# A change to a kernel

A Trainium2 kernel in Tile for eight cores. Each change is traced through the code before it is run; then its result is given, and at the end why.

## The inputs

From the reference program:

~~~python
D_MODEL = 2048
BATCH = 1
SEQ = 512
DEPTH = 2
N_MIXERS = 2
NORM_EPS = 1e-6
ATT_HEADS = 16
ATT_HEAD_DIM = 128
ATT_WIDTH = ATT_HEADS * ATT_HEAD_DIM
IDX_HEADS = 16
IDX_HEAD_DIM = 64
TOPK_MAX = 256
Q_BLOCK = 128
A_IN = 4 * ATT_WIDTH + IDX_HEADS * IDX_HEAD_DIM + IDX_HEAD_DIM + IDX_HEADS
REL_BUCKETS = 32
REL_MAX_DIST = 128
SSM_EXPAND = 2
SSM_INNER = SSM_EXPAND * D_MODEL
SSM_HEAD_DIM = 64
SSM_HEADS = SSM_INNER // SSM_HEAD_DIM
SSM_GROUPS = 8
SSM_STATE = 128
SSM_CONV = 4
SSM_CHUNK = 128
SSM_CONV_CH = SSM_INNER + 2 * SSM_GROUPS * SSM_STATE
B_IN = SSM_INNER + SSM_CONV_CH + SSM_HEADS
N_A_LAYERS = (DEPTH + N_MIXERS - 1) // N_MIXERS
N_B_LAYERS = DEPTH // N_MIXERS
kernel_name = "hybrid_dsa_ssd_interleaved"
_drawn_inputs = setup_float32
def setup_float32(seed: int = 0) -> dict:
    key = jax.random.key(0)
    ks = jax.random.split(key, 16)
    f32 = jnp.float32
    x = jax.random.normal(ks[0], (BATCH, SEQ, D_MODEL), f32)
    norm_w = 1.0 + 0.02 * jax.random.normal(ks[1], (DEPTH, D_MODEL), f32)
    a_w_in = jax.random.normal(ks[2], (N_A_LAYERS, D_MODEL, A_IN), f32) * D_MODEL ** -0.5
    a_w_out = jax.random.normal(ks[3], (N_A_LAYERS, ATT_WIDTH, D_MODEL), f32) * ATT_WIDTH ** -0.5
    rel_bias = 0.5 * jax.random.normal(ks[4], (REL_BUCKETS, ATT_HEADS), f32)
    b_w_in = jax.random.normal(ks[5], (N_B_LAYERS, D_MODEL, B_IN), f32) * D_MODEL ** -0.5
    b_conv_w = jax.random.normal(ks[6], (N_B_LAYERS, SSM_CONV, SSM_CONV_CH), f32) * SSM_CONV ** -0.5
    b_conv_b = 0.01 * jax.random.normal(ks[7], (N_B_LAYERS, SSM_CONV_CH), f32)
    dt0 = jnp.exp(jax.random.uniform(ks[8], (N_B_LAYERS, SSM_HEADS), f32,
                                     math.log(1e-3), math.log(1e-1)))
    b_dt_bias = dt0 + jnp.log(-jnp.expm1(-dt0))
    b_a_log = jnp.log(jax.random.uniform(ks[9], (N_B_LAYERS, SSM_HEADS), f32, 1.0, 16.0))
    b_d = 1.0 + 0.1 * jax.random.normal(ks[10], (N_B_LAYERS, SSM_HEADS), f32)
    b_norm_w = 1.0 + 0.02 * jax.random.normal(ks[11], (N_B_LAYERS, SSM_INNER), f32)
    b_w_out = jax.random.normal(ks[12], (N_B_LAYERS, SSM_INNER, D_MODEL), f32) * SSM_INNER ** -0.5
    final_norm_w = 1.0 + 0.02 * jax.random.normal(ks[13], (D_MODEL,), f32)
    return {"x": x, "norm_w": norm_w, "a_w_in": a_w_in, "a_w_out": a_w_out, "rel_bias": rel_bias,
            "b_w_in": b_w_in, "b_conv_w": b_conv_w, "b_conv_b": b_conv_b, "b_dt_bias": b_dt_bias,
            "b_a_log": b_a_log, "b_d": b_d, "b_norm_w": b_norm_w, "b_w_out": b_w_out,
            "final_norm_w": final_norm_w}
def setup_float32(seed=0):
    import zlib
    import numpy as np
    out = dict(_drawn_inputs(seed))
    spreads = {}
    factors = {'b_conv_b': 5.589, 'b_norm_w': 4.043, 'final_norm_w': 2.774}
    for name, (base, spread) in spreads.items():
        noise = np.random.default_rng([zlib.crc32(name.encode()), seed]).standard_normal(out[name].shape)
        drawn = base * np.exp(spread * noise) if base else spread * noise
        out[name] = __import__('jax').numpy.asarray(drawn.astype(out[name].dtype))
    for name, factor in factors.items():
        out[name] = (out[name] * factor).astype(out[name].dtype)
    return out
def setup_inputs():
    return {k: jnp.asarray(v).astype(jnp.bfloat16) for k, v in setup_float32(0).items()}
~~~

## The kernel

This version passes the check below. Parts that the changes do not touch are left out, as marked.

~~~python
import math
import numpy as np
import ml_dtypes
from concourse import mybir
import concourse.bass as bass
BF = mybir.dt.bfloat16
F32 = mybir.dt.float32
AF = mybir.ActivationFunctionType
ALU = mybir.AluOpType
AX = mybir.AxisListType
NEG = -1e30
EPS = 1e-6
D = 2048
def input_shard_spec():
    a = ("core_a", "core_b", "hbm")
    return {
        "a_w_out": (None, None, a),
        "b_w_out": (None, None, a),
        "rel_bias": (None, a),
        "b_norm_w": (None, a),
        "b_d": (None, a),
        "b_a_log": (None, a),
        "b_dt_bias": (None, a),
        "final_norm_w": (a,),
    }
class _InOrder:
    def __init__(self, tc, engine):
        self._tc, self._engine, self._last = tc, engine, None
    def __getattr__(self, name):
        fn = getattr(self._engine, name)
        return lambda *args, **kw: self.chain(fn(*args, **kw))
    def chain(self, ins):
        if self._last is not None:
            self._tc.add_manual_dep(
                ins.ins, self._last,
                mybir.DependencyInfo(mybir.DependencyClass.NoSync, mybir.DependencyReason.DATA),
                reason="program order")
        self._last = ins.ins.name
        return ins
# ... lines 40 to 57 left out
def kernel(tc, ins, outs):
    nc = tc.nc
    G = [list(range(8))]
    PE = _InOrder(tc, nc.tensor)
    AC = _InOrder(tc, nc.scalar)
    GP = _InOrder(tc, nc.gpsimd)
    SP = _InOrder(tc, nc.sync)
    VE = _InOrder(tc, nc.vector)
# ... lines 66 to 70 left out
    acs_d = nc.dram_tensor("acs_rows", [4, 1024], F32)
    skew_d = nc.dram_tensor("skew_scratch", [2, 128 * 640], BF)
# ... lines 73 to 75 left out
    def after(ins_from, trig):
        tc.add_manual_dep(
            ins_from.ins, trig.ins.name,
            mybir.DependencyInfo(mybir.DependencyClass.Sync, mybir.DependencyReason.DATA),
            reason="load behind an exchange")
    from contextlib import ExitStack
    st = ExitStack()
    with st:
        P = st.enter_context(tc.sbuf_pool(name="keep", bufs=1))
        PS = st.enter_context(tc.psum_pool(name="psum", bufs=1))
        def acc(name):
            return PS.tile([128, 512], F32, name=name, tag="acc", bufs=4)
        def sm(name):
            return PS.tile([128, 512], F32, name=name, tag="sm", bufs=2)
        def tp(name):
            return PS.tile([128, 1024], BF, name=name, tag="tp", bufs=2)
        def keep(shape, dt, name, bufs=1, tag=None):
            return P.tile(shape, dt, name=name, tag=tag or name, bufs=bufs)
        pa_cm = tc.sbuf_pool(name="phase_a", bufs=1)
        A = pa_cm.__enter__()
        px_cm = tc.sbuf_pool(name="phase_x", bufs=1)
        X = px_cm.__enter__()
        def at(shape, dt, name, tag=None, bufs=1):
            return A.tile(shape, dt, name=name, tag=tag or name, bufs=bufs)
        def xt_(shape, dt, name, tag=None, bufs=1):
            return X.tile(shape, dt, name=name, tag=tag or name, bufs=bufs)
        iq_all = at([128, 8, 64], BF, "iq_all")
        ik_all = at([128, 8, 64], BF, "ik_all")
        mask_all = at([128, 4, 2, 256], BF, "mask_all")
        oA = [keep([128, 8, 258], BF, f"oA{i}") for i in range(4)]
        hA = [keep([128, 8, 258], BF, f"hA{i}") for i in range(4)]
        x_n = [xt_([128, 2048], BF, f"x_n{j}") for j in range(4)]
        cb = keep([128, 320], BF, "cb")
        SP.dma_start(out=cb[:], in_=cb_d[:, :])
        idb, triu, delta = cb[:, 0:128], cb[:, 128:256], cb[:, 256:320]
        nw_r = xt_([16, 128], BF, "nw_r")
        w_iq = xt_([128, 16, 128], BF, "w_iq")
        pid = None
        for hf in range(2):
            for j in range(4):
                SP.dma_start(out=x_n[j][:, hf * 1024:(hf + 1) * 1024], in_=x_d[j * 128:(j + 1) * 128, hf * 1024:(hf + 1) * 1024])
                if hf == 0 and j == 0:
                    SP.dma_start(out=nw_r[:], in_=ins["norm_w"][0].rearrange("(k p) -> k p", p=128))
            if pid is None:
                pid = nc.sync.partition_id()
            SP.dma_start(out=w_iq[:, hf * 8:hf * 8 + 8, :], in_=awi[hf * 1024:(hf + 1) * 1024, bass.ds(pid * 128 + 8192, 128)].rearrange("(k p) c -> p k c", p=128))
        pid_v = nc.vector.partition_id()
        relb = at([33, 2], BF, "relb")
        nc.vector.memset(relb[:], NEG)
        SP.dma_start(out=relb[0:32, :], in_=ins["rel_bias"][:, :])
        onehot = at([33, 640], BF, "onehot")
        SP.dma_start(out=onehot[:], in_=oh_d[:, :])
        w_ikw = at([128, 16, 80], BF, "w_ikw")
        SP.dma_start(out=w_ikw[:], in_=awi[:, 9216:9296].rearrange("(k p) c -> p k c", p=128))
        def wA(name, sec):
            t = at([128, 16, 256], BF, name, tag="wA", bufs=3)
            d = SP.dma_start(out=t[:], in_=awi[:, bass.ds(pid * 256 + sec * 2048, 256)].rearrange("(k p) c -> p k c", p=128))
            return t, d
        w_k, _ = wA("w_k", 1)
        idf = keep([128, 128], F32, "idf")
        SP.dma_start(out=idf[:], in_=eye_d[:, :])
        cau = at([128, 368], F32, "cau")
        SP.dma_start(out=cau[:], in_=cau_d[:, :])
        rw = at([8, 768], BF, "rw")
        GP.memset(rw[:], 0.0)
        cw_d, cbias_d = ins["b_conv_w"][0], ins["b_conv_b"]
        vb = at([128, 16 + 256 + 4], BF, "vb")
        for lo, off, n in ((0, pid * 512, 512), (512, pid * 128 + 4096, 128), (640, pid * 128 + 5120, 128)):
            SP.dma_start(out=rw[0:4, lo:lo + n], in_=cw_d[:, bass.ds(off, n)])
            SP.dma_start(out=rw[4:5, lo:lo + n], in_=cbias_d[:, bass.ds(off, n)])
        SP.dma_start(out=rw[5:6, 0:512], in_=ins["b_norm_w"][:, :])
        SP.dma_start(out=rw[6:7, 0:256], in_=ins["norm_w"][1:2, bass.ds(pid * 256, 256)])
        onesf = keep([128, 128], F32, "onesf")
        GP.memset(onesf[:], 1.0)
        oneb = keep([128, 128], BF, "oneb")
        nc.vector.memset(oneb[:], 1.0)
        mhalf = keep([128, 4], F32, "mhalf")
        GP.memset(mhalf[:], -0.5)
        def rsqrt_cols(ss, n, width, name):
            t = P.tile([128, 4], F32, name=name + "_m", tag="rs_m", bufs=4)
            VE.tensor_scalar(t[:, 0:n], ss, 1.0 / width, EPS, op0=ALU.mult, op1=ALU.add)
            r = P.tile([128, 4], F32, name=name, tag="rs_r", bufs=16)
            GP.tensor_tensor(out=r[:, 0:n], in0=t[:, 0:n], in1=mhalf[:, 0:n], op=ALU.pow)
            return r
        def put_sum(dst, f, src, VE=nc.vector):
            VE.tensor_copy(dst[:, f:f + 1], src)
            VE.tensor_tensor(out=dst[:, f + 1:f + 2], in0=src, in1=dst[:, f:f + 1], op=ALU.subtract)
        def row_of(ps_slice, col, name, pool=None):
            dg = (pool or P).tile([128, 128], F32, name=name, tag="diag", bufs=4 if pool else 2)
            VE.tensor_scalar(dg[:], idf[:], col, None, op0=ALU.mult)
            PE.matmul(ps_slice, lhsT=onesf[:], rhs=dg[:], start=True, stop=True)
        wps = acc("warm_ps")
        for _ in range(10):
            PE.matmul(wps[:].rearrange("p (a b) -> p a b", a=4), lhsT=oneb[:], rhs=oneb[:].unsqueeze(1).to_broadcast([128, 4, 128]), start=True, stop=True)
        nwp = tp("nwp")
        PE.transpose(nwp[:, 0:16], nw_r[:], idb[0:16, 0:16])
# ... lines 172 to 176 left out
        def turn_x(hf, j):
            t = PS.tile([128, 1024], BF, name="xtp", tag="acc" if j % 2 else "tp", bufs=4 if j % 2 else 2)
            for k8 in range(8):
                k = hf * 8 + k8
                PE.transpose(t[:, k8 * 128:(k8 + 1) * 128], x_n[j][:, k * 128:(k + 1) * 128], idb)
            js = slice(j * 128, (j + 1) * 128)
            VE.tensor_tensor(
                out=xT[:, hf * 8:hf * 8 + 5, js], in0=t[:, 0:640].rearrange("p (k t) -> p k t", k=5),
                in1=nw0[:, hf * 8:hf * 8 + 5].unsqueeze(2).to_broadcast([128, 5, 128]), op=ALU.mult)
            for k8 in range(5, 8):
                k = hf * 8 + k8
                AC.activation(xT[:, k, js], t[:, k8 * 128:(k8 + 1) * 128], AF.Copy, scale=nw0[:, k:k + 1])
        def iq_step(k):
            PE.matmul(iq_ps[:], lhsT=w_iq[:, k, :], rhs=xT[:, k, :], start=k == 0, stop=k == 15)
# ... lines 191 to 204 left out
        for j in range(1, 4):
            AC.activation(x_n[j][:], x_n[j][:], AF.Square, accum_out=ss0[:, j:j + 1])
        def send(dst, src, sem, wait=True, **kw):
            inc = cc.remote_dma_broadcast_einops(dst, src, remote_sem=cc.sems[sem], **kw)
            GP.chain(cc.last_trigger)
            if wait:
                cc.wait_inc(cc.sems[sem], inc, acquire=[dst])
            return cc.last_trigger
        st_cc = tc.collective(replica_groups=G, sems=11,
                              shared_outs=[iq_all[:], ik_all[:], mask_all[:]] + [t[:] for t in oA] + [t[:] for t in hA])
        cc = st_cc.__enter__()
# ... lines 216 to 235 left out
        VE.tensor_tensor_reduce(out=x_n[0][:], in0=x_n[0][:], in1=x_n[0][:], scale=1.0, scalar=0.0,
                                       op0=ALU.mult, op1=ALU.add, accum_out=ss0[:, 0:1])
        wd = at([128, 8, 64], BF, "wd")
        VE.tensor_tensor(out=wd[:], in0=delta.unsqueeze(1).to_broadcast([128, 8, 64]),
                                in1=iw[:].unsqueeze(2).to_broadcast([128, 8, 64]), op=ALU.mult)
# ... lines 241 to 253 left out
        w_v, _ = wA("w_v", 2)
# ... lines 255 to 262 left out
        SP.dma_start(out=xo[:], in_=x_d[:, bass.ds(pid * 256, 256)].rearrange("(j p) c -> p j c", p=128))
        def wB_at(t, off, n, k0, k1, trig=None):
            d = SP.dma_start(out=t[:, k0:k1, :], in_=bwi[k0 * 128:k1 * 128, bass.ds(off, n)].rearrange("(k p) c -> p k c", p=128))
            if trig is not None:
                after(d, trig)
        def wB(name, off, n, trig=None):
            t = keep([128, 16, n], BF, name)
            half = 8 if n >= 256 else 16
            for k0 in range(0, 16, half):
                wB_at(t, off, n, k0, k0 + half, trig)
            return t
        wo = keep([128, 16, 256], BF, "wo")
        SP.dma_start(out=wo[:], in_=ins["a_w_out"][0].rearrange("(k p) c -> p k c", p=128))
        wBx = keep([128, 16, 512], BF, "wBx")
        wB_at(wBx, pid * 512 + 4096, 512, 0, 8)
        px_cm.__exit__(None, None, None)
        py_cm = tc.sbuf_pool(name="phase_y", bufs=1, reuse_waits="tile")
        Y = py_cm.__enter__()
        def yt(shape, dt, name, tag=None, bufs=1):
            return Y.tile(shape, dt, name=name, tag=tag or name, bufs=bufs)
        rs0 = rsqrt_cols(ss0[:], 4, D, "rs0")
        def proj(w, c, name):
            ps = acc(name)
            for k in range(16):
                PE.matmul(ps[:], lhsT=w[:, k, c * 128:(c + 1) * 128], rhs=xT[:, k, :], start=k == 0, stop=k == 15)
            return ps
# ... lines 289 to 291 left out
        v_n = keep([128, 4, 256], BF, "v_n")
        def scaled(dst, ps, scale):
            VE.scalar_tensor_tensor(dst, ps[:], scale, rrow[:], op0=ALU.mult, op1=ALU.mult)
        ps_k0 = acc("k_ps")
        def k0_step(k):
            PE.matmul(ps_k0[:], lhsT=w_k[:, k, 0:128], rhs=xT[:, k, :], start=k == 0, stop=k == 15)
# ... lines 298 to 305 left out
        def combine(r):
            for hf in range(2):
                PE.matmul(sc_ps[hf * 64:hf * 64 + 64, 0:256], lhsT=wd[:, r, :], rhs=rel[r][:, hf * 256:hf * 256 + 256], start=r == 0, stop=r == 7)
# ... lines 309 to 338 left out
        w_g, _ = wA("w_g", 3)
# ... lines 340 to 365 left out
        def rounds(r0, r1):
            for r in range(r0, r1):
                m8 = yt([128, 8], F32, f"m8_{r}", tag="m8", bufs=16)
                src_ = score if r == 0 else work
                nc.vector.max(m8[:], src_[:])
                if r < 15:
                    nc.vector.match_replace(out=work[:], in_to_replace=m8[:], in_values=src_[:], imm_value=-3e38)
                GP.tensor_copy(La[:, r * 8:r * 8 + 8], m8[0:64, :])
                GP.tensor_copy(Lb[:, (15 - r) * 8:(16 - r) * 8], m8[64:128, :])
                for job in jobs[2 * r:2 * r + 2]:
                    if r < 15:
                        job()
# ... lines 378 to 400 left out
        trig_m = cc.last_trigger
        cc.wait_inc(cc.sems[1], inc, acquire=[mask_all[:]])
        for job in jobs[30:]:
            job()
        def vproj(j):
            ps = acc("v_ps")
            for k in range(16):
                PE.matmul(ps[:, 0:256], lhsT=xT[:, k, j * 128:(j + 1) * 128], rhs=w_v[:, k, :], start=k == 0, stop=k == 15)
            AC.activation(v_n[:, j, :], ps[:, 0:256], AF.Copy, scale=rs0[:, j:j + 1])
# ... lines 410 to 422 left out
        def logits(i):
            V, S = (nc.vector, nc.scalar) if i == 0 else (VE, AC)
            W = (i + 1) * 128
# ... lines 426 to 454 left out
        def add_mask(i):
            W = (i + 1) * 128
            bias[i] = yt([128, 2, W], BF, f"bias{i}")
            GP.tensor_tensor(out=bias[i][:], in0=Th[:, :, 512 - W:512],
                             in1=mask_all[:, i].rearrange("p h f -> p (h f)")[:, 0:W].unsqueeze(1).to_broadcast([128, 2, W]), op=ALU.add)
        pTs = {}
        def pvt(i):
            W = (i + 1) * 128
            for h in range(2):
                pt = tp("ptp")
                for b in range(i + 1):
                    PE.transpose(pt[:, b * 128:(b + 1) * 128], pns[i, h][:, b * 128:(b + 1) * 128], idb)
                pT = keep([128, 512], BF, f"pT{i}{h}", tag="pT", bufs=2)
                AC.activation(pT[:, 0:W], pt[:, 0:W], AF.Copy)
                pTs[i, h] = pT
        def pv(i):
            ts = slice(i * 128, (i + 1) * 128)
            op = keep([128, 256], BF, f"op{i}", tag="op", bufs=2)
            for h in range(2):
                o = sm("o_ps")
                for b in range(i + 1):
                    PE.matmul(o[:, 0:128], lhsT=v_n[:, b, h * 128:(h + 1) * 128], rhs=pTs[i, h][:, b * 128:(b + 1) * 128], start=b == 0, stop=b == i)
                VE.tensor_tensor(out=op[:, h * 128:(h + 1) * 128], in0=o[:, 0:128], in1=sg[:, h, ts], op=ALU.mult)
            return send(oA[i][:, :, 0:256], op[:], 2 + i, repeat="R p f -> S p R f")
        xnat = [keep([128, 256], BF, f"xnat{i}") for i in range(4)]
        wos = {}
        def wout(i):
            ps = acc("wo_ps")
            for j in range(2):
                o_ = ps[:, j * 128:(j + 1) * 128]
                PE.matmul(o_, lhsT=xo[:, i, j * 128:(j + 1) * 128], rhs=idb, start=True, stop=False)
                for hh in range(16):
                    PE.matmul(o_, lhsT=wo[:, hh, j * 128:(j + 1) * 128],
                                     rhs=oA[i][:, hh // 2, (hh % 2) * 128:(hh % 2 + 1) * 128], start=False, stop=hh == 15)
            wos[i] = ps
        def wout_ev(i):
            ps = wos[i]
            hp = P.tile([128, 258], BF, name=f"hp{i}", tag="hp", bufs=2)
            for j in range(2):
                VE.tensor_scalar(hp[:, j * 128:(j + 1) * 128], ps[:, j * 128:(j + 1) * 128], cols[:, j, 6:7], None, op0=ALU.mult)
            sq = P.tile([128, 256], BF, name=f"wsq{i}", tag="wsq", bufs=2)
            AC.activation(sq[:], ps[:, 0:256], AF.Square)
            xb = P.tile([128, 256], BF, name=f"xb{i}", tag="xb", bufs=2)
            AC.activation(xb[:], ps[:, 0:256], AF.Copy)
            wos[i] = hp, sq, xb
        def wout_fin(i):
            hp, sq, xb = wos[i]
            s1 = sm("ss_ps")
            for j in range(2):
                PE.matmul(s1[:, 0:1], lhsT=sq[:, j * 128:(j + 1) * 128], rhs=oneb[:, 0:1], start=j == 0, stop=j == 1)
            put_sum(hp, 256, s1[:, 0:1], VE)
            send(hA[i][:], hp[:], 6 + i, repeat="R p f -> S p R f")
            xt = tp("xbt")
            for j in range(2):
                PE.transpose(xt[:, j * 128:(j + 1) * 128], xb[:, j * 128:(j + 1) * 128], idb)
            AC.activation(xnat[i][:], xt[:, 0:256], AF.Copy)
        vproj(0)
        logits(0)
# ... lines 513 to 530 left out
        wout_fin(0)
        wBz = wB("wBz", pid * 512, 512, cc.last_trigger)
        logits(2)
        gproj(3)
# ... lines 535 to 537 left out
        py_cm.__exit__(None, None, None)
        pa_cm.__exit__(None, None, None)
        Bp = st.enter_context(tc.sbuf_pool(name="phase_b", bufs=1, reuse_waits="tile"))
        def bt(shape, dt, name, bufs=2, tag=None):
            return Bp.tile(shape, dt, name=name, tag=tag or name, bufs=bufs)
        wob = bt([128, 32, 256], BF, "wob", 1)
        uA = [bt([128, 8, 514], BF, f"uA{i}", 1) for i in range(4)]
        fA = oA
        state = bt([128, 8, 64], F32, "state", 1)
        T = [dict() for _ in range(4)]
        def gathered_rs(buf, f, width, name):
            s = bt([128, 4], F32, name + "_s", 1)
            VE.tensor_reduce(out=s[:, 0:1], in_=buf[:, :, f:f + 2], axis=AX.XY, op=ALU.add)
            return rsqrt_cols(s[:, 0:1], 1, width, name)
        def group(i, specs, name, mid=None):
            ps = acc(name)
            for c, (w, c0) in enumerate(specs):
                if c == 2 and mid is not None:
                    mid()
                for k in range(16):
                    PE.matmul(ps[:, c * 128:(c + 1) * 128], lhsT=w[:, k, c0:c0 + 128],
                                     rhs=hA[i][:, k // 2, (k % 2) * 128:(k % 2 + 1) * 128], start=k == 0, stop=k == 15)
            return ps
        def prep_rs(*tiles):
            n, i0 = len(tiles), tiles[0]
            ss = bt([128, 4], F32, f"rs1_{i0}_s", 1)
            for q, i in enumerate(tiles):
                VE.tensor_reduce(out=ss[:, q:q + 1], in_=hA[i][:, :, 256:258], axis=AX.XY, op=ALU.add)
            rs = T[i0]["rs"] = rsqrt_cols(ss[:, 0:n], n, D, f"rs1_{i0}")
            T[i0]["dg"] = []
            for q, i in enumerate(tiles):
                dg = P.tile([128, 128], F32, name=f"dg1_{i}", tag="diag", bufs=2)
                VE.tensor_scalar(dg[:], idf[:], rs[:, q:q + 1], None, op0=ALU.mult)
                T[i0]["dg"].append(dg)
        def prep(*tiles):
            n, i0 = len(tiles), tiles[0]
            rs = T[i0]["rs"]
            pd = sm("dt_ps")
            for q, i in enumerate(tiles):
                for k in range(16):
                    PE.matmul(pd[:, q * 8:q * 8 + 8], lhsT=hA[i][:, k // 2, (k % 2) * 128:(k % 2 + 1) * 128], rhs=wBd[:, k, :], start=k == 0, stop=k == 15)
            rp = sm("rb_ps")
            for q, i in enumerate(tiles):
                dg = T[i0]["dg"][q]
                PE.matmul(rp[:, q * 128:(q + 1) * 128], lhsT=onesf[:], rhs=dg[:], start=True, stop=True)
            rb = bt([128, n, 128], F32, f"rb{i0}", 1)
            AC.activation(rb[:], rp[:, 0:n * 128].rearrange("p (q t) -> p q t", q=n), AF.Copy)
            d0 = bt([128, n, 8], F32, f"d0_{i0}", 1)
            for q in range(n):
                VE.scalar_tensor_tensor(d0[:, q, :], pd[:, q * 8:q * 8 + 8], rs[:, q:q + 1], dtb, op0=ALU.mult, op1=ALU.add)
            T[i0]["d0"] = d0
            for q, i in enumerate(tiles):
                T[i].update(rb=rb[:, q, :])
        def prep_da(*tiles):
            n, i0 = len(tiles), tiles[0]
            dt = bt([128, n, 8], F32, f"dt_{i0}", 1)
            AC.activation(dt[:], T[i0]["d0"][:], AF.Softplus)
            back = bt([128, 1], F32, "back", 1)
            AC.activation(back[:], mhalf[:, 0:1], AF.Exp)
            dA = bt([128, n, 8], F32, f"dA_{i0}", 1)
            GP.tensor_tensor(out=dA[:], in0=dt[:], in1=arow[:].unsqueeze(1).to_broadcast([128, n, 8]), op=ALU.mult)
            hi = bt([128, n, 8], BF, f"hi_{i0}", 1)
            GP.tensor_copy(hi[:], dA[:])
            lo = bt([128, n, 8], BF, f"lo_{i0}", 1)
            GP.tensor_tensor(out=lo[:], in0=dA[:], in1=hi[:], op=ALU.subtract)
            for q, i in enumerate(tiles):
                T[i].update(dt=dt[:, q, :], hi=hi[:, q, :], lo=lo[:, q, :])
        def rows(*tiles):
            n = len(tiles)
            pt = sm("at_ps")
            for q, i in enumerate(tiles):
                o_ = pt[0:8, q * 128:(q + 1) * 128]
                PE.matmul(o_, lhsT=T[i]["hi"], rhs=triu, start=True, stop=False)
                PE.matmul(o_, lhsT=T[i]["lo"], rhs=triu, start=False, stop=True)
            rt = bt([8, n * 128], F32, f"rows{tiles[0]}", 1, tag="rows" if n == 2 else None)
            VE.tensor_copy(rt[:], pt[0:8, 0:n * 128])
            for q, i in enumerate(tiles):
                SP.dma_start(out=acs_d[i, :].rearrange("(h t) -> h t", h=8), in_=rt[:, q * 128:(q + 1) * 128])
        def fetch(i):
            SP.dma_start(out=Rb[:, i % 2], in_=acs_d[i:i + 1, :].to_broadcast([128, 1024]))
        def taps(i, cv, c0, ks, n=2):
            xc = T[i]["xc"]
            for k in ks:
                for c in range(n):
                    w = chalf[:, c0 + c, k:k + 1]
                    if k == 0:
                        VE.tensor_scalar(cv[:, c, :], xc[:, c0 + c, 0:128], w, chalf[:, c0 + c, 4:5], op0=ALU.mult, op1=ALU.add)
                    else:
                        VE.scalar_tensor_tensor(cv[:, c, :], xc[:, c0 + c, k:k + 128], w, cv[:, c, :], op0=ALU.mult, op1=ALU.add)
        def xtaps(i, ks):
            if "cvx" not in T[i]:
                T[i]["cvx"] = bt([128, 4, 128], F32, "cvx", 1)
            taps(i, T[i]["cvx"], 0, ks, 2 if i else 4)
        def projx(i):
            rb = T[i]["rb"]
            if i == 0:
                T[i]["xc"] = bt([128, 6, 131], BF, "xc")
                GP.memset(T[i]["xc"][:, :, 0:3], 0.0)
            xc = T[i]["xc"]
            pg = group(i, [(wBB, 0), (wBC, 0)], "bc_ps")
            VE.tensor_tensor(out=xc[:, 4:6, 3:131], in0=pg[:, 0:256].rearrange("p (c t) -> p c t", c=2),
                             in1=rb.unsqueeze(1).to_broadcast([128, 2, 128]), op=ALU.mult)
            cv = T[i]["cv"] = bt([128, 2, 128], F32, "cv", 1)
            taps(i, cv, 4, range(4))
            thb = bt([128, 2, 128], F32, "thb", 1, tag="thx")
            AC.activation(thb[:], cv[:], AF.Tanh)
            T[i]["thb"] = thb
        def projxx(i):
            xc, rb = T[i]["xc"], T[i]["rb"]
            pg = group(i, [(wBx, c * 128) for c in range(4)], "x_ps")
            VE.tensor_tensor(out=xc[:, 0:4, 3:131], in0=pg[:].rearrange("p (c t) -> p c t", c=4),
                             in1=rb.unsqueeze(1).to_broadcast([128, 4, 128]), op=ALU.mult)
            if i < 3:
                T[i + 1]["xc"] = bt([128, 6, 131], BF, "xc")
                GP.tensor_copy(T[i + 1]["xc"][:, :, 0:3], xc[:, :, 128:131])
            xbc = T[i]["xbc"] = bt([128, 2, 128], BF, "xbc")
            VE.scalar_tensor_tensor(xbc[:], T[i]["thb"][:], 1.0, T[i]["cv"][:], op0=ALU.add, op1=ALU.mult)
        def projz(i, mid=None):
            t = T[i]
            pg = group(i, [(wBz, c * 128) for c in range(4)], "z_ps", mid)
            xs = t["xs"] = bt([128, 4, 128], BF, "xs", 1)
            thx = bt([128, 4, 128], F32, "thx", 1)
            zz = t["zz"] = bt([128, 4, 128], F32, "zz", 1)
            def scale_z():
                VE.scalar_tensor_tensor(zz[:], pg[:].rearrange("p (c t) -> p c t", c=4), 0.5,
                                        t["rb"].unsqueeze(1).to_broadcast([128, 4, 128]), op0=ALU.mult, op1=ALU.mult)
            n = 2 if i else 4
            AC.activation(thx[:, 0:n], t["cvx"][:, 0:n], AF.Tanh)
            VE.scalar_tensor_tensor(xs[:, 0:n], thx[:, 0:n], 1.0, t["cvx"][:, 0:n], op0=ALU.add, op1=ALU.mult)
            scale_z()
            thz = t["thz"] = bt([128, 4, 128], F32, "thz", 1)
        def conv_pe(i):
            t = T[i]
            xc, xs = t["xc"], t["xs"]
            ps = acc("cv_ps")
            for c in range(2):
                o_ = ps[:, c * 128:(c + 1) * 128]
                PE.matmul(o_, lhsT=dcv[:, c, 4, :], rhs=oneb[:], start=True, stop=False)
                for k in range(4):
                    PE.matmul(o_, lhsT=dcv[:, c, k, :], rhs=xc[:, c + 2, k:k + 128], start=False, stop=k == 3)
            thc = bt([128, 2, 128], F32, "thx2", 1)
            pv_ = ps[:, 0:256].rearrange("p (c t) -> p c t", c=2)
            AC.activation(thc[:], pv_, AF.Tanh)
            VE.scalar_tensor_tensor(xs[:, 2:4], thc[:], 1.0, pv_, op0=ALU.add, op1=ALU.mult)
            Ch = t["Ch"] = bt([128, 8, 128], BF, "Ch", 1)
            VE.tensor_tensor(out=Ch[:], in0=t["Eo"][:], in1=t["xbc"][:, 1, :].unsqueeze(1).to_broadcast([128, 8, 128]), op=ALU.mult)
        def tanh_z(i):
            AC.activation(T[i]["thz"][:], T[i]["zz"][:], AF.Tanh)
        def decay(i):
            t = T[i]
            hi, lo = t["hi"], t["lo"]
            pc = sm("acs_ps")
            PE.matmul(pc[:, 0:8], lhsT=triu, rhs=hi, start=True, stop=False)
            PE.matmul(pc[:, 0:8], lhsT=triu, rhs=lo, start=False, stop=True)
            pacs = bt([128, 8], F32, "pacs")
            VE.tensor_copy(pacs[:], pc[:, 0:8])
            E = t["E"] = bt([128, 8, 128], BF, "E", 1)
            if i == 0:
                nacs = bt([128, 8], F32, "nacs", 1)
                VE.tensor_scalar(nacs[:], pc[:, 0:8], -1.0, None, op0=ALU.mult)
                Rs = []
                for q in range(2):
                    R = acc("R_ps")
                    for hh in range(4):
                        h = q * 4 + hh
                        o_ = R[:, hh * 128:(hh + 1) * 128]
                        PE.matmul(o_, lhsT=hi[:, h:h + 1].to_broadcast([128, 128]), rhs=triu, start=True, stop=False)
                        PE.matmul(o_, lhsT=lo[:, h:h + 1].to_broadcast([128, 128]), rhs=triu, start=False, stop=True)
                    Rs.append(R[:].rearrange("p (h t) -> p h t", h=4))
                arg = [bt([128, 4, 128], F32, "arg0", 1, tag="Eo"), bt([128, 4, 128], F32, "arg1", 1, tag="Ch")]
                for hh in range(4):
                    VE.tensor_scalar(arg[0][:, hh, :], Rs[0][:, hh, :], nacs[:, hh:hh + 1], 0.0, op0=ALU.add, op1=ALU.min)
                    AC.activation(arg[1][:, hh, :], Rs[1][:, hh, :], AF.Relu, bias=pacs[:, 4 + hh:5 + hh], scale=-1.0)
                AC.activation(E[:, 0:4, :], arg[0][:], AF.Exp)
                AC.activation(E[:, 4:8, :], arg[1][:], AF.Exp, scale=-1.0)
                return
            R = Rb[:, i % 2].rearrange("p (h t) -> p h t", h=8)
            Eo = t["Eo"] = bt([128, 8, 128], BF, "Eo", 1)
            AC.activation(Eo[:], R, AF.Exp)
            if i < 3:
                cd = t["cd"] = bt([128, 8], F32, "cd")
                AC.activation(cd[:], R[:, :, 127], AF.Exp)
            for h in range(8):
                AC.activation(R[:, h, :], R[:, h, :], AF.Relu, bias=pacs[:, h:h + 1], scale=-1.0)
        def decay_exp(i):
            AC.activation(T[i]["E"][:], Rb[:, i % 2].rearrange("p (h t) -> p h t", h=8), AF.Exp, scale=-1.0)
        def turn(i):
            t = T[i]
            xs = t["xs"]
            xtp = tp("xs_t")
            xbc = t["xbc"]
            pcb = sm("cb_ps")
            PE.matmul(pcb[:, 0:128], lhsT=xbc[:, 0, :], rhs=xbc[:, 1, :], start=True, stop=True)
            for c in range(5):
                PE.transpose(xtp[:, c * 128:(c + 1) * 128], xs[:, c, :] if c < 4 else xbc[:, 0, :], idb)
            cbm = t["cbm"] = bt([128, 128], BF, "cbm")
            VE.tensor_tensor(out=cbm[:], in0=pcb[:, 0:128], in1=triu, op=ALU.mult)
            xt = t["xt"] = bt([128, 8, 64], BF, "xt", 1)
            VE.tensor_tensor(out=xt[:], in0=xtp[:, 0:512].rearrange("p (h c) -> p h c", h=8),
                             in1=t["dt"].unsqueeze(2).to_broadcast([128, 8, 64]), op=ALU.mult)
            if i < 3:
                Bn = t["Bn"] = bt([128, 128], BF, "Bn")
                AC.activation(Bn[:], xtp[:, 512:640], AF.Copy)
        def gates(i):
# ... lines 742 to 746 left out
            sz = t["sz"] = bt([128, 4, 128], BF, "sz", 1)
            VE.scalar_tensor_tensor(sz[:], t["thz"][:], 1.0, t["zz"][:], op0=ALU.add, op1=ALU.mult)
            if i < 3:
                xd = t["xd"] = bt([128, 8, 64], BF, "xd", 1)
                GP.tensor_tensor(out=xd[:], in0=t["xt"][:], in1=E[:, :, 127].unsqueeze(2).to_broadcast([128, 8, 64]), op=ALU.mult)
                if i:
                    sd = t["sd"] = bt([128, 8, 64], F32, "sd", 1, tag="zz")
                    GP.tensor_tensor(out=sd[:], in0=state[:], in1=t["cd"][:].unsqueeze(2).to_broadcast([128, 8, 64]), op=ALU.mult)
        def ssd(i):
            t = T[i]
            xs, xt, Gm = t["xs"], t["xt"], t["Gm"]
            if i:
                Ch, stb = t["Ch"], T[i - 1]["stb"]
            y = acc("y_ps")
            for c in range(4):
                PE.matmul(y[:, c * 128:(c + 1) * 128], lhsT=dsk[:, c, :], rhs=xs[:, c, :], start=c == 0, stop=False)
            for h in range(8):
                o_ = y[(h % 2) * 64:(h % 2 + 1) * 64, (h // 2) * 128:(h // 2 + 1) * 128]
                PE.matmul(o_, lhsT=xt[:, h, :], rhs=Gm[:, h, :], start=False, stop=i == 0 and h > 5)
                if i:
                    PE.matmul(o_, lhsT=stb[:, h, :], rhs=Ch[:, h, :], start=False, stop=h > 5)
            u0 = bt([128, 4, 128], BF, "u0", 1)
            sq = t["sq"] = bt([128, 4, 128], BF, "usq", 1)
            up = t["up"] = bt([128, 514], BF, "up", 1)
            yv = y[:].rearrange("p (c t) -> p c t", c=4)
            for c0, c1 in ((0, 4),) if i < 3 else ((0, 2), (2, 4)):
                VE.tensor_tensor(out=u0[:, c0:c1], in0=yv[:, c0:c1], in1=t["sz"][:, c0:c1], op=ALU.mult)
                AC.activation(sq[:, c0:c1], u0[:, c0:c1], AF.Square)
                for c in range(c0, c1):
                    VE.tensor_scalar(up[:, c * 128:(c + 1) * 128], u0[:, c, :], cols[:, c, 5:6], None, op0=ALU.mult)
                if c1 == 2:
                    send(uA[i][:, :, 0:256], up[:, 0:256], i, repeat="R p f -> S p R f")
        def ssd_fin(i):
            sq, up = T[i]["sq"], T[i]["up"]
            s1 = sm("uss_ps")
            for c in range(4):
                PE.matmul(s1[:, 0:1], lhsT=sq[:, c, :], rhs=oneb[:, 0:1], start=c == 0, stop=c == 3)
            put_sum(up, 512, s1[:, 0:1], VE)
            if i < 3:
                send(uA[i][:], up[:], i, repeat="R p f -> S p R f")
            else:
                send(uA[i][:, :, 256:514], up[:, 256:514], 8, repeat="R p f -> S p R f")
        def carry(i):
            t = T[i]
            S = sm("S_ps")
            PE.matmul(S[:], lhsT=t["Bn"][:], rhs=t["xd"][:].rearrange("p h c -> p (h c)"), start=True, stop=True)
            Sv = S[:].rearrange("p (h c) -> p h c", h=8)
            if i == 0:
                VE.tensor_copy(state[:], Sv)
            else:
                VE.tensor_tensor(out=state[:], in0=Sv, in1=t["sd"][:], op=ALU.add)
        def carry_copy(i):
            stb = T[i]["stb"] = bt([128, 8, 64], BF, "stb")
            AC.activation(stb[:], state[:], AF.Copy)
        def out_mm(i, k0, k1, f0=0, f1=256):
            if k0 == 0:
                T[i]["ob", f0] = acc("ob_ps")
            ps = T[i]["ob", f0]
            for n in range(k0, k1):
                r, c = n % 16 // 2, n // 16 * 2 + n % 2
                PE.matmul(ps[:, 0:f1 - f0], lhsT=uA[i][:, r, c * 128:(c + 1) * 128], rhs=wob[:, r * 4 + c, f0:f1], start=n == 0, stop=n == 31)
        def out_rs(i):
            T[i]["rs2"] = gathered_rs(uA[i], 512, 4096, f"rs2_{i}")
            T[i]["x2"] = bt([128, 256], F32, "x2", 1)
            T[i]["fp"] = bt([128, 258], BF, "fp")
            T[i]["ssf"] = bt([128, 2], F32, "ssf")
        def out_b(i, f0=0, f1=256):
            t = T[i]
            x2, fp, ssf = t["x2"], t["fp"], t["ssf"]
            q = int(f0 > 0)
            VE.scalar_tensor_tensor(x2[:, f0:f1], t["ob", f0][:, 0:f1 - f0], t["rs2"][:, 0:1], xnat[i][:, f0:f1], op0=ALU.mult, op1=ALU.add)
            sqo = bt([128, 256], BF, "sqo", 1)
            AC.activation(sqo[:, f0:f1], x2[:, f0:f1], AF.Square, accum_out=ssf[:, q:q + 1])
            VE.tensor_tensor(out=fp[:, f0:f1], in0=x2[:, f0:f1], in1=fnw[:, f0:f1], op=ALU.mult)
            if f1 < 256:
                send(fA[i][:, :, f0:f1], fp[:, f0:f1], 4 + i, repeat="R p f -> S p R f")
                return
            if q:
                VE.tensor_tensor(out=ssf[:, 0:1], in0=ssf[:, 0:1], in1=ssf[:, 1:2], op=ALU.add)
            put_sum(fp, 256, ssf[:, 0:1], VE)
            send(fA[i][:, :, f0:258], fp[:, f0:258], 9 if q else 4 + i, repeat="R p f -> S p R f")
        def final(i):
            rs = gathered_rs(fA[i], 256, D, f"rs3_{i}")
            o = bt([128, 8, 256], BF, "o")
            rows = outs[0][0, i * 128:(i + 1) * 128, :].rearrange("t (r c) -> t r c", r=8)
            if i < 2:
                for r in range(0, 8, 2):
                    GP.tensor_scalar(o[:, r:r + 2], fA[i][:, r:r + 2, 0:256], rs[:, 0:1], 1.0, op0=ALU.mult, op1=ALU.mult)
                SP.dma_start(out=rows, in_=o[:])
            else:
                VE.tensor_scalar(o[:, 0:4], fA[i][:, 0:4, 0:256], rs[:, 0:1], None, op0=ALU.mult)
                if i == 3:
                    SP.dma_start(out=rows[:, 0:4], in_=o[:, 0:4])
                AC.activation(o[:, 4:6], fA[i][:, 4:6, 0:256], AF.Copy, scale=rs[:, 0:1])
                GP.tensor_scalar(o[:, 6:8], fA[i][:, 6:8, 0:256], rs[:, 0:1], 1.0, op0=ALU.mult, op1=ALU.mult)
                if i == 3:
                    nc.scalar.dma_start(out=rows[:, 4:8], in_=o[:, 4:8])
                else:
                    SP.dma_start(out=rows, in_=o[:])
        prep_rs(0)
        wout(1)
        pvt(3)
        prep(0)
        wout_ev(1)
        pv(3)
        prep_da(0)
        wout_fin(1)
        for k0 in range(0, 32, 8):
            after(SP.dma_start(out=wob[:, k0:k0 + 8, :], in_=ins["b_w_out"][0, k0 * 128:(k0 + 8) * 128, :].rearrange("(k p) c -> p k c", p=128)), cc.last_trigger)
        projx(0)
        projxx(0)
# ... lines 858 to 864 left out
        wout_fin(2)
        rows(1)
        wout(3)
        wout_ev(3)
        tanh_z(0)
        decay(0)
        Rb = keep([128, 2, 1024], F32, "Rb", tag="wo")
        fetch(1)
        turn(0)
        wout_fin(3)
        st_cc.__exit__(None, None, None)
        st_cc = tc.collective(replica_groups=G, sems=10, shared_outs=[t[:] for t in uA] + [t[:] for t in fA])
        cc = st_cc.__enter__()
        projx(1)
        gates(0)
        projxx(1)
        ssd(0)
        for i in range(1, 4):
            decay(i)
            xtaps(i, (0,))
            def mid():
                ssd_fin(i - 1)
                if i == 1:
                    prep_rs(2, 3)
                carry(i - 1)
                xtaps(i, (1, 2, 3))
                if i == 3:
                    final(1)
            projz(i, mid)
            if i == 1:
                prep(2, 3)
            conv_pe(i)
            decay_exp(i)
            tanh_z(i)
            carry_copy(i - 1)
            if i == 2:
                final(0)
            if i < 3:
                if i == 1:
                    prep_da(2, 3)
                projx(i + 1)
                turn(i)
                out_mm(i - 1, 0, 16)
                if i == 1:
                    rows(2, 3)
                    fetch(2)
                    fetch(3)
                out_rs(i - 1)
                gates(i)
                out_mm(i - 1, 16, 32)
                out_b(i - 1)
                projxx(i + 1)
                ssd(i)
        turn(3)
        gates(3)
        out_mm(2, 0, 16)
        out_rs(2)
        ssd(3)
        out_mm(2, 16, 28)
        ssd_fin(3)
        out_mm(2, 28, 32)
        out_b(2)
        out_rs(3)
        wps = acc("warm_ps")
        for _ in range(8):
            PE.matmul(wps[:].rearrange("p (a b) -> p a b", a=4), lhsT=oneb[:], rhs=oneb[:].unsqueeze(1).to_broadcast([128, 4, 128]), start=True, stop=True)
        out_mm(3, 0, 32, 0, 128)
        final(2)
        out_b(3, 0, 128)
        out_mm(3, 0, 32, 128, 256)
        out_b(3, 128, 256)
        final(3)
        st_cc.__exit__(None, None, None)
~~~

## The check

Each version is built for the chip and then run in the instruction-level simulator with its race detector on. The run must end, and the outputs must be finite and agree with the reference within bounds. A version can fail by a data race, a semaphore race, a deadlock, NaN or inf, wrong values, a read of memory that it has not written, or a refusal by the build. The simulator fills memory that was never written with NaN and refuses most reads of bytes that still belong to an earlier tile. Tile gives a tile its slot at its first write; tiles of one tag take their slots in the order in which the code first writes them, while other ready work may be reordered; a deadlock over slots is found when the kernel is built. The race detector takes semaphore waits and drains, with what follows from them, as order. Queue order serves between TensorE's matmuls and transposes, except in the row-tile case below; on another engine it does not order a compute instruction's write after an earlier compute instruction's read, whatever the distance. It also counts as data races, when nothing orders them, two engines on one PSUM bank and 32-partition quadrant, reads included; two matmuls from different row tiles of one tiling mode into one bank and quadrant; and two Pool instructions in which different Q7 cores both read or both write the same 16 partitions, the cores being counted from each operand's start partition. A wait on an engine's compute instruction covers its earlier compute instructions. Most reads of SBUF or PSUM bytes last written under another tensor's name are refused, padding included.

## Change 1, to the kernel above

~~~diff
--- before.py
+++ after.py
@@ -102,7 +102,7 @@
         iq_all = at([128, 8, 64], BF, "iq_all")
         ik_all = at([128, 8, 64], BF, "ik_all")
         mask_all = at([128, 4, 2, 256], BF, "mask_all")
-        oA = [keep([128, 8, 258], BF, f"oA{i}") for i in range(4)]
+        oA = [keep([128, 8, 260], BF, f"oA{i}") for i in range(4)]
         hA = [keep([128, 8, 258], BF, f"hA{i}") for i in range(4)]
         x_n = [xt_([128, 2048], BF, f"x_n{j}") for j in range(4)]
         cb = keep([128, 320], BF, "cb")
@@ -158,8 +158,7 @@
             GP.tensor_tensor(out=r[:, 0:n], in0=t[:, 0:n], in1=mhalf[:, 0:n], op=ALU.pow)
             return r
         def put_sum(dst, f, src, VE=nc.vector):
-            VE.tensor_copy(dst[:, f:f + 1], src)
-            VE.tensor_tensor(out=dst[:, f + 1:f + 2], in0=src, in1=dst[:, f:f + 1], op=ALU.subtract)
+            VE.tensor_copy(dst[:, f:f + 2].bitcast(F32), src)
         def row_of(ps_slice, col, name, pool=None):
             dg = (pool or P).tile([128, 128], F32, name=name, tag="diag", bufs=4 if pool else 2)
             VE.tensor_scalar(dg[:], idf[:], col, None, op0=ALU.mult)
@@ -545,9 +544,9 @@
         fA = oA
         state = bt([128, 8, 64], F32, "state", 1)
         T = [dict() for _ in range(4)]
-        def gathered_rs(buf, f, width, name):
+        def gathered_rs(buf, f, width, name, n=1):
             s = bt([128, 4], F32, name + "_s", 1)
-            VE.tensor_reduce(out=s[:, 0:1], in_=buf[:, :, f:f + 2], axis=AX.XY, op=ALU.add)
+            VE.tensor_reduce(out=s[:, 0:1], in_=buf[:, :, f:f + 2 * n].bitcast(F32), axis=AX.XY, op=ALU.add)
             return rsqrt_cols(s[:, 0:1], 1, width, name)
         def group(i, specs, name, mid=None):
             ps = acc(name)
@@ -562,7 +561,7 @@
             n, i0 = len(tiles), tiles[0]
             ss = bt([128, 4], F32, f"rs1_{i0}_s", 1)
             for q, i in enumerate(tiles):
-                VE.tensor_reduce(out=ss[:, q:q + 1], in_=hA[i][:, :, 256:258], axis=AX.XY, op=ALU.add)
+                VE.tensor_reduce(out=ss[:, q:q + 1], in_=hA[i][:, :, 256:258].bitcast(F32), axis=AX.XY, op=ALU.add)
             rs = T[i0]["rs"] = rsqrt_cols(ss[:, 0:n], n, D, f"rs1_{i0}")
             T[i0]["dg"] = []
             for q, i in enumerate(tiles):
@@ -627,7 +626,7 @@
         def xtaps(i, ks):
             if "cvx" not in T[i]:
                 T[i]["cvx"] = bt([128, 4, 128], F32, "cvx", 1)
-            taps(i, T[i]["cvx"], 0, ks, 2 if i else 4)
+            taps(i, T[i]["cvx"], 0, ks, 4 if i < 3 else 2)
         def projx(i):
             rb = T[i]["rb"]
             if i == 0:
@@ -661,10 +660,12 @@
             def scale_z():
                 VE.scalar_tensor_tensor(zz[:], pg[:].rearrange("p (c t) -> p c t", c=4), 0.5,
                                         t["rb"].unsqueeze(1).to_broadcast([128, 4, 128]), op0=ALU.mult, op1=ALU.mult)
-            n = 2 if i else 4
+            n = 4 if i < 3 else 2
+            if i < 3:
+                scale_z()
             AC.activation(thx[:, 0:n], t["cvx"][:, 0:n], AF.Tanh)
             VE.scalar_tensor_tensor(xs[:, 0:n], thx[:, 0:n], 1.0, t["cvx"][:, 0:n], op0=ALU.add, op1=ALU.mult)
-            scale_z()
+            t["scale_z"] = scale_z
             thz = t["thz"] = bt([128, 4, 128], F32, "thz", 1)
         def conv_pe(i):
             t = T[i]
@@ -679,8 +680,10 @@
             pv_ = ps[:, 0:256].rearrange("p (c t) -> p c t", c=2)
             AC.activation(thc[:], pv_, AF.Tanh)
             VE.scalar_tensor_tensor(xs[:, 2:4], thc[:], 1.0, pv_, op0=ALU.add, op1=ALU.mult)
+        def c_decayed(i):
+            t = T[i]
             Ch = t["Ch"] = bt([128, 8, 128], BF, "Ch", 1)
-            VE.tensor_tensor(out=Ch[:], in0=t["Eo"][:], in1=t["xbc"][:, 1, :].unsqueeze(1).to_broadcast([128, 8, 128]), op=ALU.mult)
+            GP.tensor_tensor(out=Ch[:], in0=t["Eo"][:], in1=t["xbc"][:, 1, :].unsqueeze(1).to_broadcast([128, 8, 128]), op=ALU.mult)
         def tanh_z(i):
             AC.activation(T[i]["thz"][:], T[i]["zz"][:], AF.Tanh)
         def decay(i):
@@ -808,25 +811,24 @@
         def out_rs(i):
             T[i]["rs2"] = gathered_rs(uA[i], 512, 4096, f"rs2_{i}")
             T[i]["x2"] = bt([128, 256], F32, "x2", 1)
-            T[i]["fp"] = bt([128, 258], BF, "fp")
-            T[i]["ssf"] = bt([128, 2], F32, "ssf")
+            T[i]["fp"] = bt([128, 260], BF, "fp")
         def out_b(i, f0=0, f1=256):
             t = T[i]
-            x2, fp, ssf = t["x2"], t["fp"], t["ssf"]
+            x2, fp = t["x2"], t["fp"]
             q = int(f0 > 0)
             VE.scalar_tensor_tensor(x2[:, f0:f1], t["ob", f0][:, 0:f1 - f0], t["rs2"][:, 0:1], xnat[i][:, f0:f1], op0=ALU.mult, op1=ALU.add)
             sqo = bt([128, 256], BF, "sqo", 1)
-            AC.activation(sqo[:, f0:f1], x2[:, f0:f1], AF.Square, accum_out=ssf[:, q:q + 1])
+            AC.activation(sqo[:, f0:f1], x2[:, f0:f1], AF.Square, accum_out=fp[:, 256 + 2 * q:258 + 2 * q].bitcast(F32))
             VE.tensor_tensor(out=fp[:, f0:f1], in0=x2[:, f0:f1], in1=fnw[:, f0:f1], op=ALU.mult)
             if f1 < 256:
                 send(fA[i][:, :, f0:f1], fp[:, f0:f1], 4 + i, repeat="R p f -> S p R f")
                 return
             if q:
-                VE.tensor_tensor(out=ssf[:, 0:1], in0=ssf[:, 0:1], in1=ssf[:, 1:2], op=ALU.add)
-            put_sum(fp, 256, ssf[:, 0:1], VE)
-            send(fA[i][:, :, f0:258], fp[:, f0:258], 9 if q else 4 + i, repeat="R p f -> S p R f")
+                send(fA[i][:, :, f0:260], fp[:, f0:260], 9, repeat="R p f -> S p R f")
+            else:
+                send(fA[i][:, :, 0:258], fp[:, 0:258], 4 + i, repeat="R p f -> S p R f")
         def final(i):
-            rs = gathered_rs(fA[i], 256, D, f"rs3_{i}")
+            rs = gathered_rs(fA[i], 256, D, f"rs3_{i}", 2 if i == 3 else 1)
             o = bt([128, 8, 256], BF, "o")
             rows = outs[0][0, i * 128:(i + 1) * 128, :].rearrange("t (r c) -> t r c", r=8)
             if i < 2:
@@ -834,15 +836,16 @@
                     GP.tensor_scalar(o[:, r:r + 2], fA[i][:, r:r + 2, 0:256], rs[:, 0:1], 1.0, op0=ALU.mult, op1=ALU.mult)
                 SP.dma_start(out=rows, in_=o[:])
             else:
-                VE.tensor_scalar(o[:, 0:4], fA[i][:, 0:4, 0:256], rs[:, 0:1], None, op0=ALU.mult)
+                VE.tensor_scalar(o[:, 0:3], fA[i][:, 0:3, 0:256], rs[:, 0:1], None, op0=ALU.mult)
                 if i == 3:
-                    SP.dma_start(out=rows[:, 0:4], in_=o[:, 0:4])
-                AC.activation(o[:, 4:6], fA[i][:, 4:6, 0:256], AF.Copy, scale=rs[:, 0:1])
-                GP.tensor_scalar(o[:, 6:8], fA[i][:, 6:8, 0:256], rs[:, 0:1], 1.0, op0=ALU.mult, op1=ALU.mult)
+                    SP.dma_start(out=rows[:, 0:3], in_=o[:, 0:3])
+                AC.activation(o[:, 5:7], fA[i][:, 5:7, 0:256], AF.Copy, scale=rs[:, 0:1])
+                VE.tensor_scalar(o[:, 3:5], fA[i][:, 3:5, 0:256], rs[:, 0:1], None, op0=ALU.mult)
+                GP.tensor_scalar(o[:, 7:8], fA[i][:, 7:8, 0:256], rs[:, 0:1], 1.0, op0=ALU.mult, op1=ALU.mult)
                 if i == 3:
-                    nc.scalar.dma_start(out=rows[:, 4:8], in_=o[:, 4:8])
+                    nc.scalar.dma_start(out=rows[:, 3:8], in_=o[:, 3:8])
                 else:
-                    SP.dma_start(out=rows, in_=o[:])
+                    T[i]["store"] = lambda: after(SP.dma_start(out=rows, in_=o[:]), cc.last_trigger)
         prep_rs(0)
         wout(1)
         pvt(3)
@@ -888,12 +891,15 @@
                     prep_rs(2, 3)
                 carry(i - 1)
                 xtaps(i, (1, 2, 3))
+                c_decayed(i)
                 if i == 3:
                     final(1)
             projz(i, mid)
             if i == 1:
                 prep(2, 3)
-            conv_pe(i)
+            if i == 3:
+                conv_pe(3)
+                T[3]["scale_z"]()
             decay_exp(i)
             tanh_z(i)
             carry_copy(i - 1)
@@ -903,8 +909,8 @@
                 if i == 1:
                     prep_da(2, 3)
                 projx(i + 1)
+                out_mm(i - 1, 0, 16)
                 turn(i)
-                out_mm(i - 1, 0, 16)
                 if i == 1:
                     rows(2, 3)
                     fetch(2)
@@ -926,12 +932,15 @@
         out_b(2)
         out_rs(3)
         wps = acc("warm_ps")
-        for _ in range(8):
+        for _ in range(5):
             PE.matmul(wps[:].rearrange("p (a b) -> p a b", a=4), lhsT=oneb[:], rhs=oneb[:].unsqueeze(1).to_broadcast([128, 4, 128]), start=True, stop=True)
-        out_mm(3, 0, 32, 0, 128)
+        out_mm(3, 0, 16, 0, 128)
+        out_mm(3, 0, 16, 128, 256)
+        out_mm(3, 16, 32, 0, 128)
         final(2)
         out_b(3, 0, 128)
-        out_mm(3, 0, 32, 128, 256)
+        out_mm(3, 16, 32, 128, 256)
         out_b(3, 128, 256)
+        T[2]["store"]()
         final(3)
         st_cc.__exit__(None, None, None)
~~~

### Trace

1. The hunks in order.
 - `oA` widens from 258 to 260 columns; `fA = oA`.
 - `put_sum` becomes one fp32 copy into a bitcast pair of bf16 columns.
 - `gathered_rs` and `prep_rs` reduce those pairs as fp32; `gathered_rs` takes `n`.
 - `xtaps` and `projz` use four channels for i<3 and two for i=3. `scale_z` moves ahead of the Tanh for i<3 and is deferred for i=3.
 - `conv_pe` loses `Ch`, which moves to `c_decayed` on Pool.
 - `out_rs`/`out_b`: `fp` is 260 wide, `ssf` goes, and `accum_out` lands in `fp`.
 - `final`: new split 0:3, 5:7, 3:5, 7:8; the store of tile 2 is deferred.
 - Loop: `c_decayed(i)` in `mid`, `conv_pe` only for i=3, `out_mm` ahead of `turn`.
 - Tail: 5 warm matmuls, and `out_mm(3)` in four interleaved parts.

2. Are the bitcasts legal? `hA` rows are 258 bf16 = 516 bytes = 129 fp32, and column 256 is byte 512. `oA` rows are 520 bytes = 130 fp32. `uA` rows are 1028 bytes = 257 fp32, with column 512 at byte 1024. `fp` columns 256 and 258 are bytes 512 and 516. Every offset and row step is a multiple of 4, as the Trainium skill's SBUF page asks of an operand's start. The views are [128,8,1], or [128,8,2] for n=2. Aligned.

3. Do writer and reader agree on the pair? `wout_fin` calls `put_sum(hp, 256, s1[:, 0:1], VE)`, then sends 258 columns; `prep_rs` reads 256:258 as fp32. `ssd_fin` writes `up` 512:514, and both send forms end at 514; `gathered_rs(uA[i], 512, ...)` reads one fp32 per rank. The old hi plus lo pair became the fp32 value itself, so the sum is no less precise. The copy's source is PSUM and its destination SBUF, legal on VectorE. The DMA carries bf16-typed bytes without arithmetic. A low half may look like a bf16 NaN, but no printed compute instruction reads those columns as bf16: `final` reads 0:256, `wout` reads 0:256 and `group` stops at 256.

4. Are all `fA` sum columns written before the read? For i<3, `out_b` runs once with q=0: `accum_out` writes `fp` 256:258 and the send covers 0:258; `final` reads 256:258. For i=3, part one writes 256:258 with q=0 and sends only 0:128 on semaphore 7. Part two has f0=128, q=1, writes 258:260 and sends 128:260 on semaphore 9. Both partial sums travel in the second send, and n=2 reads 256:260. Columns 258:260 of tiles 0 to 2 are never written and never read. The ten semaphores 0..9 keep their uses: 0-3 `uA`, 4-7 `fA`, 8 the tail of `uA`, 9 the tail of `fA`.

5. Does the ScalarE accumulator write beside VectorE's `fp` writes leave a race? The send now reads bytes from two engines in one tile; Tile derives those waits. During the in-flight send of `fp` 0:128, part two writes 128:256 and 258:260, which are disjoint. `fp` has two slots; tile 3 reuses tile 1's, whose send is long past.

6. Is `xs` complete without `conv_pe` at i=1 and 2? `xtaps(i, (0,))` and `(1,2,3)` now cover c=0..3 of `cvx`, with `chalf` rows 0..3 as tile 0 already uses. Tanh and the xs product cover 0:4. At i=3 channels 0:2 come from the taps and 2:4 from `conv_pe(3)`. All four are written before `turn(3)`.

7. Is `zz` written before `tanh_z`? For i<3, including a projz(0) in unprinted lines, it is written inside `projz`. For i=3 `T[3]["scale_z"]()` precedes `decay_exp(3)` and `tanh_z(3)`. The closure holds its own `pg`, `zz` and `t`. Tag `zz` first writes run zz(1), sd(1), zz(2), sd(2), zz(3); sd(2) is consumed by `carry(2)` inside `mid` before zz(3). No inversion.

8. Can holding z_ps(3) longer starve `acc`? The order near it is bc_ps(3), ob(1), x_ps(3), y(2), z(3), cv(3). cv(3) takes ob(1)'s slot, released by `out_b(1)`, which VectorE runs earlier. ScalarE's thc Tanh needs only the cv matmuls, and VectorE then reaches `scale_z`. No cycle.

9. Does `c_decayed` have its inputs? `Eo` is made in `decay(i)` at the loop head for i≥1, `xbc` in `projxx(i)` one trip before. All operands are SBUF, so Pool may touch them, and all start at partition 0, so each core keeps its 16 partitions. `Ch` has one slot: Ch(1) waits for arg1's Exp from `decay(0)`, Ch(2) for the `ssd(1)` matmuls, Ch(3) for `ssd(2)`, all earlier in the code. Pool's preceding entries in `mid` are the `ssd_fin(i-1)` trigger and, at i=1, the pow; neither needs Ch(i). `ssd(i)` reads Ch later. The next `Eo` write waits on Pool's read through Tile. Part of `gates` is left out; its printed Pool operations come after Ch.

10. Does moving `out_mm(i-1, 0, 16)` ahead of `turn(i)` hang PE? It needs uA[i-1], sent in `ssd_fin(i-1)` inside `mid`, plus an `acc` slot. Those senders do not depend on `turn(i)`. Closed.

11. Do the interleaved `out_mm(3)` groups clear each other's bits? The PSUM page of the Trainium skill says a first matmul clears bits over its whole bank on the written quadrants. The keys `("ob",0)` and `("ob",128)` are separate [128,512] fp32 tiles, one 2 KiB bank each. Recent `acc` order is ob(2), y(3), warm, ob(3,0), ob(3,128); the last reuses y(3), read in `ssd(3)` already issued on VectorE. For n<16, c is 0 or 1, columns 0:256; for n≥16, columns 256:512. Start falls at n=0 and stop at n=31 in each group.

12. Does `final` cover all eight ranks once? 0:3, 3:5, 5:7, 7:8 do. Tile 3 stores 0:3 and 3:8. Tile 2's lambda holds its own `rows` and `o`; it runs before `final(3)`, and tag `o` has two slots, with o3 taking o1's. Its extra wait is on the trigger of the last send, which does not need the store. The same helper already delays the `wob` loads.

13. Space: each `oA` gains 32 bytes, 128 in all; `fp` gains 4 bytes a tile before padding and `ssf` disappears. The growth is small and the total cannot be formed.

14. No fault stands. The riskiest new access is the fp32 pair in `fp` written by ScalarE's accumulator and shipped as bf16 bytes; step 4 closes it through `fA[i][:, :, f0:260]` and the n=2 reduction. The forecast is that the version should pass; the remaining doubt lies in how bf16-typed DMA bytes holding half an fp32 are treated.

Verdict before the run: it passes the check (chance of passing: 80 in 100).

### Result

The version produced NaN or inf.

~~~text
concourse.bass_interp.WorkerFailure: Worker process crashed during simulation: 2 (exit code 1), 4 (exit code 1), 6 (exit code 1), 7 (exit code 1), 8 (exit code 1)
Worker 2 raised bass_rust.NonfiniteError: hp0_1005 has 1 nan elements, 0.0030281007751937986%
(The other workers' errors are in this exception's `raised`, and on stderr.)
~~~

## Trying a fix

The message counts 1 NaN in `hp0_1005`; 0.0030281% is 1 of 33024 = 128 × 258, the whole bf16 view that `wout_fin(0)` ships with `send(hA[i][:], hp[:], ...)`. Change 1's `put_sum` stores an fp32 sum over columns 256:258. Its low 16 mantissa bits form a bf16 element, and bits 14 to 7 all set make that NaN or inf. Step 3 saw the pattern but considered only compute reads, not the send. `up` and the `accum_out` pairs in `fp` carry the same slip. A repair can put finite bf16 values in every shipped column. A rounded value plus its remainder does so without depending on how a remote send treats a bitcast view. Both partial sums of tile 3 can stay separate, as the change wants.

~~~diff
--- before.py
+++ after.py
@@ -159,5 +159,6 @@
             return r
         def put_sum(dst, f, src, VE=nc.vector):
-            VE.tensor_copy(dst[:, f:f + 2].bitcast(F32), src)
+            VE.tensor_copy(dst[:, f:f + 1], src)
+            VE.tensor_tensor(out=dst[:, f + 1:f + 2], in0=src, in1=dst[:, f:f + 1], op=ALU.subtract)
         def row_of(ps_slice, col, name, pool=None):
             dg = (pool or P).tile([128, 128], F32, name=name, tag="diag", bufs=4 if pool else 2)
@@ -547,5 +548,5 @@
         def gathered_rs(buf, f, width, name, n=1):
             s = bt([128, 4], F32, name + "_s", 1)
-            VE.tensor_reduce(out=s[:, 0:1], in_=buf[:, :, f:f + 2 * n].bitcast(F32), axis=AX.XY, op=ALU.add)
+            VE.tensor_reduce(out=s[:, 0:1], in_=buf[:, :, f:f + 2 * n], axis=AX.XY, op=ALU.add)
             return rsqrt_cols(s[:, 0:1], 1, width, name)
         def group(i, specs, name, mid=None):
@@ -562,5 +563,5 @@
             ss = bt([128, 4], F32, f"rs1_{i0}_s", 1)
             for q, i in enumerate(tiles):
-                VE.tensor_reduce(out=ss[:, q:q + 1], in_=hA[i][:, :, 256:258].bitcast(F32), axis=AX.XY, op=ALU.add)
+                VE.tensor_reduce(out=ss[:, q:q + 1], in_=hA[i][:, :, 256:258], axis=AX.XY, op=ALU.add)
             rs = T[i0]["rs"] = rsqrt_cols(ss[:, 0:n], n, D, f"rs1_{i0}")
             T[i0]["dg"] = []
@@ -813,12 +814,14 @@
             T[i]["x2"] = bt([128, 256], F32, "x2", 1)
             T[i]["fp"] = bt([128, 260], BF, "fp")
+            T[i]["ssf"] = bt([128, 2], F32, "ssf")
         def out_b(i, f0=0, f1=256):
             t = T[i]
-            x2, fp = t["x2"], t["fp"]
+            x2, fp, ssf = t["x2"], t["fp"], t["ssf"]
             q = int(f0 > 0)
             VE.scalar_tensor_tensor(x2[:, f0:f1], t["ob", f0][:, 0:f1 - f0], t["rs2"][:, 0:1], xnat[i][:, f0:f1], op0=ALU.mult, op1=ALU.add)
             sqo = bt([128, 256], BF, "sqo", 1)
-            AC.activation(sqo[:, f0:f1], x2[:, f0:f1], AF.Square, accum_out=fp[:, 256 + 2 * q:258 + 2 * q].bitcast(F32))
+            AC.activation(sqo[:, f0:f1], x2[:, f0:f1], AF.Square, accum_out=ssf[:, q:q + 1])
             VE.tensor_tensor(out=fp[:, f0:f1], in0=x2[:, f0:f1], in1=fnw[:, f0:f1], op=ALU.mult)
+            put_sum(fp, 256 + 2 * q, ssf[:, q:q + 1], VE)
             if f1 < 256:
                 send(fA[i][:, :, f0:f1], fp[:, f0:f1], 4 + i, repeat="R p f -> S p R f")
~~~

Every sum column becomes a rounded bf16 value or its finite remainder, and all readers add both. Tile 3 fills 256:258 and 258:260 before its second send, which carries 128:260 to the n=2 reduction. `ssf` returns with two small slots, which fitted before beside slightly narrower `oA` tiles. The remaining risk is a second fault among the reordered operations that the early stop hid, such as `c_decayed` on Pool or the later store. Chance of passing: 86 in 100.

The patched version passed the check.

The run confirms that finite bf16 values in the sum columns remove the error, and nothing further failed; the patched version was not run on a chip. The patch removes the bit patterns that the check refused; it mends no harm that a chip would have met. It gives up the one-copy `put_sum` and the accumulator write straight into `fp`, and adds a `put_sum` ahead of tile 3's first send. No hunk was tested alone.

"Considered only compute reads, not the send" is false: step 3 says that the DMA carries the bytes "without arithmetic".

## Why change 1 failed

The rule comes from the message: finiteness is judged in bf16, the dtype of the tile and of the view that `send` reads, and not by the fp32 value packed there. Whether the `put_sum` write or the following `send` raised the error is not named.

Before the change each pair held a rounded bf16 value and its remainder, both finite.

On a chip no harm follows and only the checker objects: the send is a copy with equal dtypes, and the sum columns are reduced only as F32.

The trace in hindsight. Step 3 met the cause and closed it: "A low half may look like a bf16 NaN, but no printed compute instruction reads those columns as bf16". It assumed that only a bf16 compute read could raise an error. The check lists NaN or inf as a failure apart from wrong values, and the printed lines showed `hp` declared BF, written through a bitcast and sent as `hp[:]` in BF. With evenly spread low bits, about 1 value in 256 has such a pattern; over 128 partitions, eight cores and four `hp` tiles, a NaN or inf pattern was almost certain.

Step 14's remaining doubt, bf16-typed DMA bytes holding half an fp32, came near the fault, but its riskiest access was placed in `fp`; `hp` comes first. Its claim that step 4 closes that access is false too: step 4 shows that the columns are written and sent, not that their bf16 halves are finite. Step 2's alignment count and step 4's column coverage hold, and the patched version keeps those columns. Step 14's "No fault stands" is false under this check.

To carry over. When a change packs fp32 bits into a tile declared bf16, check how the simulator judges that tile's elements: the low halves can read as NaN although the fp32 value is finite and nothing computes on them as bf16.
